# A change to a kernel

A Trainium2 kernel in Tile. Each change is traced through the code before it is run; then its result is given, and at the end why.

## The inputs

From the reference program:

~~~python
D_MODEL = 1024
BATCH = 1
SEQ = 256
DEPTH = 2
N_A = DEPTH // 2
N_B = DEPTH - N_A
N_HEADS = 8
HEAD_DIM = D_MODEL // (2 * N_HEADS)
V_DIM = 2 * HEAD_DIM
CONV_WIDTH = 3
N_GROUPS = 4
EXPERTS_PER_GROUP = 4
N_EXPERTS = N_GROUPS * EXPERTS_PER_GROUP
TOP_K = 2
D_EXPERT = D_MODEL // 2
Q_BLOCK = 128
EPS = 1e-6
NEG_INF = -1e30
kernel_name = "yoco_shortconv_diffattn_hmoe_adaln"
_drawn_inputs = setup_inputs
def setup_inputs(seed: int = 0) -> dict:
    key = jax.random.key(seed)
    ks = iter(jax.random.split(key, 40))
    D = D_MODEL
    f32 = jnp.float32
    def nrm(shape, s):
        return jax.random.normal(next(ks), shape, f32) * s
    return {
        "x": nrm((BATCH, SEQ, D), 1.0),
        "c": nrm((BATCH, D), 1.0),
        "mod_w": nrm((DEPTH, D, 6 * D), 0.5 * D ** -0.5),
        "mod_b": nrm((DEPTH, 6 * D), 0.02),
        "norm_mix_g": 1.0 + nrm((DEPTH, D), 0.02),
        "norm_ffn_g": 1.0 + nrm((DEPTH, D), 0.02),
        "conv_in_w": nrm((N_A, D, 3 * D), D ** -0.5),
        "conv_w": nrm((N_A, CONV_WIDTH, D), CONV_WIDTH ** -0.5),
        "conv_b": nrm((N_A, D), 0.02),
        "conv_out_w": nrm((N_A, D, D), D ** -0.5),
        "kv_mod_w": nrm((D, 2 * D), 0.5 * D ** -0.5),
        "kv_mod_b": nrm((2 * D,), 0.02),
        "kv_norm_g": 1.0 + nrm((D,), 0.02),
        "kv_w": nrm((D, 2 * D), D ** -0.5),
        "q_w": nrm((N_B, D, D), D ** -0.5),
        "lam_q1": nrm((N_B, HEAD_DIM), 0.1),
        "lam_k1": nrm((N_B, HEAD_DIM), 0.1),
        "lam_q2": nrm((N_B, HEAD_DIM), 0.1),
        "lam_k2": nrm((N_B, HEAD_DIM), 0.1),
        "subln_g": 1.0 + nrm((N_B, V_DIM), 0.02),
        "o_w": nrm((N_B, D, D), D ** -0.5),
        "router_group_w": nrm((DEPTH, D, N_GROUPS), D ** -0.5),
        "router_group_b": nrm((DEPTH, N_GROUPS), 0.01),
        "router_exp_w": nrm((DEPTH, D, N_EXPERTS), D ** -0.5),
        "router_exp_b": nrm((DEPTH, N_EXPERTS), 0.01),
        "exp_w1": nrm((DEPTH, N_EXPERTS, D, D_EXPERT), D ** -0.5),
        "exp_w3": nrm((DEPTH, N_EXPERTS, D, D_EXPERT), D ** -0.5),
        "exp_w2": nrm((DEPTH, N_EXPERTS, D_EXPERT, D), D_EXPERT ** -0.5),
        "final_norm_g": 1.0 + nrm((D,), 0.02),
    }
def setup_inputs(seed=0):
    import zlib
    import numpy as np
    out = dict(_drawn_inputs(seed))
    spreads = {}
    factors = {'norm_mix_g': 3.212,
     'norm_ffn_g': 3.769,
     'conv_b': 6.073,
     'kv_mod_b': 5.704,
     'kv_norm_g': 8.0,
     'lam_q1': 4.506,
     'lam_k1': 5.762,
     'lam_q2': 4.751,
     'lam_k2': 8.0,
     'subln_g': 7.807,
     'router_group_b': 6.49,
     'router_exp_b': 7.587,
     'final_norm_g': 2.743}
    for name, (base, spread) in spreads.items():
        noise = np.random.default_rng([zlib.crc32(name.encode()), seed]).standard_normal(out[name].shape)
        drawn = base * np.exp(spread * noise) if base else spread * noise
        out[name] = __import__('jax').numpy.asarray(drawn.astype(out[name].dtype))
    for name, factor in factors.items():
        out[name] = (out[name] * factor).astype(out[name].dtype)
    return out
~~~

## The kernel

This version passes the check below. Parts that the changes do not touch are left out, as marked.

~~~python
import math
from contextlib import ExitStack
import concourse.bass as bass
import concourse.tile as tile
from concourse import mybir
from concourse._compat import with_exitstack
from concourse.masks import make_identity
F32 = mybir.dt.float32
FR = mybir.dt.float32r
BF16 = mybir.dt.bfloat16
I32 = mybir.dt.int32
ALU = mybir.AluOpType
AF = mybir.ActivationFunctionType
AX = mybir.AxisListType
PSUM = bass.MemoryType.PSUM
D = 1024
S = 256
K = 8
NH = 8
NE = 16
CAP = 64
EPS = 1e-6
LAMBDA_INIT = 0.8 - 0.6 * math.exp(-0.3)
NW = 15
NT = 11
LA = 3
OV = 3, 6
@with_exitstack
def tile_yoco_trunk(ctx: ExitStack, tc: tile.TileContext,
                    x, c, mod_w, mod_b, norm_mix_g, norm_ffn_g, conv_in_w, conv_w, conv_b,
                    conv_out_w, kv_mod_w, kv_mod_b, kv_norm_g, kv_w, q_w, lam_q1, lam_k1,
                    lam_q2, lam_k2, subln_g, o_w, router_group_w, router_group_b,
                    router_exp_w, router_exp_b, exp_w1, exp_w3, exp_w2, final_norm_g, out):
    nc = tc.nc
    PE, V, A, G = nc.tensor, nc.vector, nc.scalar, nc.gpsimd
    const = ctx.enter_context(tc.tile_pool(name="const", bufs=1))
    wp = ctx.enter_context(tc.tile_pool(name="wp", bufs=NW))
    bigp = ctx.enter_context(tc.tile_pool(name="bigp", bufs=4))
    rowp = ctx.enter_context(tc.tile_pool(name="rowp", bufs=2))
    p2k = ctx.enter_context(tc.tile_pool(name="p2k", bufs=NT))
    p1 = ctx.enter_context(tc.tile_pool(name="p1", bufs=1))
    sm = ctx.enter_context(tc.tile_pool(name="sm", bufs=1))
    acc = ctx.enter_context(tc.tile_pool(name="acc", bufs=8, space=PSUM))
    ctx.enter_context(tc.manual_schedule())
    def ps(name):
        return acc.tile([128, 512], F32, name=name, tag="acc")
    def hi_part(hi, a):
        A.activation(hi, a, AF.Copy)
    def lo_part(eng, lo, a, hi):
        eng.tensor_tensor(lo, a, hi.bitcast(F32), op=ALU.subtract)
    def t2k(name, dt=F32, n=512):
        return p2k.tile([128, n], dt, name=name, tag="t2k")
    def pk(w):
        return w.rearrange("(p k) f -> p k f", p=128)
    def kp(w):
        return w.rearrange("(k p) f -> p k f", p=128)
    def half(h):
        return slice(512 * h, 512 * h + 512)
    stream = []
    def add(*ks, n=2):
        for i in range(n):
            for key, src in ks:
                m = src.shape[1] // n
                stream.append((key, i * m, src[:, i * m:i * m + m]))
    def mod_chunk(l, v, h):
        add((("mod", l, v, h), pk(mod_w[l][:, half(2 * v + h)])))
    def pair(l, n, last=False):
        es = (2 * n, 2 * n + 1)
        add(*((("w1", l, e), pk(exp_w1[l, e])) for e in es))
        add(*((("w3", l, e), pk(exp_w3[l, e])) for e in es), n=4 if last else 2)
        if last:
            for h in range(2):
                add(*((("w2", l, e, h), pk(exp_w2[l, e])[:, :, half(h)]) for e in es), n=2 + 2 * h)
        else:
            add(*((("w2", l, e), pk(exp_w2[l, e])) for e in es))
    for v in range(2):
        for h in range(2):
            mod_chunk(0, v, h)
    CIN = [(blk, j) for j in range(2) for blk in "cvb"]
# ... lines 80 to 91 left out
    for h in range(4):
        add((("kv", h), pk(kv_w[:, half(h)])))
        if h < 2:
            mod_chunk(1, 0, h)
            if h == 1:
                mod_chunk(1, 1, 0)
        else:
            mod_chunk(1, (1, 2)[h - 2], (1, 0)[h - 2])
    for h, vs in enumerate((((2, 1),), ((3, 0), (3, 1)))):
# ... lines 101 to 110 left out
    where, size, tiles = {}, {}, {}
    for i, (key, k0, src) in enumerate(stream):
        where[key, k0] = i
        size[key] = src.shape[1]
    nxt = [0]
    part = [None, 2048]
    def upto(n):
        while nxt[0] < min(n, len(stream)):
            key, k0, src = stream[nxt[0]]
            kn, fn = src.shape[1:]
            if kn * fn < 2048:
                if part[1] == 2048:
                    part[:] = [wp.tile([128, 2048], F32, name="w"), 0]
                w = part[0][:, part[1]:part[1] + kn * fn].rearrange("p (n f) -> p n f", n=kn)
                part[1] += kn * fn
            else:
                w = wp.tile([128, kn, fn], F32, name="w")
            nc.sync.dma_start(w, src)
            tiles[key, k0] = w
            nxt[0] += 1
    def W(key, k, n=1):
        k0 = k - k % size[key]
        upto(where[key, k0] + 1)
        w = tiles[key, k0]
        return w[:, k - k0, :] if n == 1 else w[:, k - k0:k - k0 + n, :]
    prepared, order = {}, []
    def prepare(n):
        while len(prepared) < min(n, len(order)):
            kk = order[len(prepared)]
            w = W(*kk)
            hi, lo = t2k("whi", FR), t2k("wlo", FR)
            hi_part(hi, w)
            lo_part(V if kk[1] % 4 == 1 and kk[0] not in (("q", 1), ("o", 0), ("o", 1)) else G, lo, w, hi)
            prepared[kk] = hi, lo
    def parts(key, k):
        prepare(order.index((key, k)) + LA)
        return prepared[key, k]
    class Proj:
        def __init__(self, key, xh, xl, across, name):
            self.key, self.xh, self.xl, self.across = key, xh, xl, across
            self.p = [ps(name), ps(name)]
            if across:
                for p in self.p:
                    PE.matmul(p, lhsT=zero.to_broadcast([128, 128]), rhs=zero.to_broadcast([128, 512]),
                              start=True, stop=False)
        def step(self, k, tts=(0, 1)):
            wh, wl = parts(self.key, k)
            xh, xl = self.xh(k), self.xl(k)
            for i, (w, x) in enumerate(((wh, xh), (wh, xl), (wl, xh))):
                first, last = k + i == 0, k + i == K + 1
                if self.across:
                    for b in range(4):
                        PE.matmul(self.p[b // 2][:, 256 * (b % 2):256 * (b % 2) + 256],
                                  lhsT=w[:, 128 * b:128 * b + 128], rhs=x,
                                  start=False, stop=last and b % 2 == 1)
                else:
                    for tt in tts:
                        PE.matmul(self.p[tt], lhsT=x[:, 128 * tt:128 * tt + 128], rhs=w,
                                  start=first, stop=last)
    xs = const.tile([128, 2, D], F32, name="xs")
    for tt in range(2):
        nc.sync.dma_start(xs[:, tt], x[0, 128 * tt:128 * tt + 128, :])
    R = const.tile([42, 512], F32, name="R")
# ... lines 174 to 185 left out
    ident = const.tile([128, 128], F32, name="ident")
    make_identity(nc, ident)
    neghalf = const.tile([128, 16], F32, name="neghalf")
    G.memset(neghalf, -0.5)
    sel4 = const.tile([128, 1], F32, name="sel4")
# ... lines 191 to 193 left out
    zero = const.tile([128, 1], BF16, name="zero")
    G.memset(zero, 0.0)
    ones = const.tile([128, 128], F32, name="ones")
    G.memset(ones, 1.0)
    iot = const.tile([128, 128], F32, name="iot")
    G.iota(iot, pattern=[[1, 128]], base=0, channel_multiplier=0,
           allow_small_or_imprecise_dtypes=True)
    tri = const.tile([128, 128], F32, name="tri")
# ... lines 202 to 204 left out
    low4 = const.tile([128, 4, 4], F32, name="low4")
# ... lines 206 to 208 left out
    tmp = wp.tile([128, 2048], F32, name="w")
# ... lines 210 to 217 left out
    rb = const.tile([128, 2, 20], F32, name="rb")
# ... lines 219 to 230 left out
    Rc = const.tile([128, K, 21], F32, name="Rc")
    V.tensor_copy(Rc, pcol[:, 0:21 * K].rearrange("p (k v) -> p k v", k=K))
    cact = const.tile([128, K], F32, name="cact")
    A.activation(cact, Rc[:, :, 20], AF.Silu)
    def gemv_pe(key):
        p = ps("pg")
        for i in range(2):
            for j in range(4):
                PE.matmul(p[32 * j:32 * j + 32], lhsT=cact[:, 4 * i + j:4 * i + j + 1].to_broadcast([128, 32]), rhs=W(key, 4 * i + j),
                          start=i == 0, stop=i == 1)
        g = t2k("gsb")
        A.activation(g, p, AF.Copy)
        return g, sel4
    def gemv_v(key):
        g = t2k("gsb")
        def op(k):
            if k == 0:
                V.tensor_scalar(g, W(key, 0), cact[:, 0:1], None, op0=ALU.mult)
            else:
                V.scalar_tensor_tensor(g, W(key, k), cact[:, k:k + 1], g, op0=ALU.mult, op1=ALU.add)
        def add_bias(r):
            V.scalar_tensor_tensor(g[0:42], R, ident[0:42, r:r + 1], g[0:42], op0=ALU.mult, op1=ALU.add)
        return g, ones[:, 0:1], op, add_bias
    waiting, running, ready = [], [], []
    def step(n):
        for _ in range(n):
# ... lines 257 to 271 left out
    def finish(age=0):
        while ready and ready[0][1] >= age:
            ready.pop(0)[0].finish()
    def tick(n):
        step(n)
        for t in ready:
            t[1] += 1
        finish(3)
    class Cols:
        def __init__(self, keys):
            self.keys, self.pc = list(keys), None
            self.part = []
        def next_key(self):
            return self.keys[len(self.part)]
        def finish(self):
            if self.pc is None:
                self.pc = sm.tile([128, K], F32, name="pcs", bufs=4)
                self.h = 0
            g, s = self.part[self.h]
            p = ps("pc")
            rng = slice(64 * self.h, 64 * self.h + 64)
            for k in range(K):
                PE.matmul(p[rng, k:k + 1], lhsT=g[:, k::8], rhs=s, start=True, stop=True)
            V.tensor_copy(self.pc[rng], p[rng, 0:K])
            self.h += 1
    class Row:
        def __init__(self, l, v):
            self.l, self.v = l, v
            self.row = rowp.tile([128, D], F32, name="row")
            self.part, self.h = [], 0
        def next_key(self):
            return "mod", self.l, self.v, len(self.part)
        def bias(self, h):
            return 12 * self.l + 2 * self.v + h
        def finish(self):
            g, s = self.part[self.h]
            p = ps("pr")
            if s is sel4:
                row_bias(p, self.bias(self.h), start=True, stop=False)
            PE.matmul(p, lhsT=s.to_broadcast([128, 128]), rhs=g, start=s is not sel4, stop=True)
            A.activation(self.row[:, half(self.h)], p, AF.Copy)
            self.h += 1
    def pe_start(task):
        task.part.append(gemv_pe(task.next_key()))
    def at_once(task):
        pe_start(task)
        task.finish()
    def mod_cols(l, v):
        return Cols([("mod", l, v, h) for h in range(2)])
    def shift_scale(prefix, csh, csc, v, gidx):
        sh = const.tile([128, K], F32, name=prefix + "sh")
        V.tensor_add(sh, csh.pc, Rc[:, :, v])
        gsc = const.tile([128, K], F32, name=prefix + "gs")
        V.scalar_tensor_tensor(gsc, csc.pc, 1.0, Rc[:, :, v + 1], op0=ALU.add, op1=ALU.add)
        V.tensor_mul(gsc, gsc, Rc[:, :, gidx])
        return sh, gsc
    def row_bias(p, r, **kw):
        PE.matmul(p, lhsT=ident[0:42, r:r + 1].to_broadcast([42, 128]), rhs=R, **kw)
    class Norm:
        def __init__(self):
            self.ss = sm.tile([128, 2, 2], F32, name="ss", bufs=2)
        def square(self, tt, h):
            A.activation(t2k("sq"), xs[:, tt, half(h)], AF.Square, accum_out=self.ss[:, tt, h:h + 1])
        def rstd(self):
            ms = sm.tile([128, 2], F32, name="ms", bufs=2)
            V.tensor_add(ms, self.ss[:, :, 0], self.ss[:, :, 1])
            V.tensor_scalar(ms, ms, 1.0 / D, EPS, op0=ALU.mult, op1=ALU.add)
            rstd = sm.tile([128, 2], F32, name="rstd", bufs=2)
            G.tensor_tensor(rstd, ms, neghalf[:, 0:2], op=ALU.pow)
            return rstd
        def apply(self):
            rstd = self.rstd()
            xn = bigp.tile([128, 2, D], F32, name="xn", tag="big")
            V.tensor_scalar(xn[:, 0], xs[:, 0], rstd[:, 0:1], None, op0=ALU.mult)
            A.activation(xn[:, 1], xs[:, 1], AF.Copy, scale=rstd[:, 1:2])
            return xn
    def transposed(xn, k2):
        p = ps("ph")
        for kk in range(2):
            for tt in range(2):
                PE.transpose(p[:, 256 * kk + 128 * tt:256 * kk + 128 * tt + 128],
                             xn[:, tt, 2 * k2 + kk::8], ident)
        return p
    def pairs(p):
        return p.rearrange("p (k t) -> p k t", k=2)
    def modulate(h, mod, k, on_v, src=None):
        sh, gsc = mod
        src = h if src is None else src
        if on_v:
            V.tensor_scalar(h, src, gsc[:, k:k + 1], sh[:, k:k + 1], op0=ALU.mult, op1=ALU.add)
        else:
            A.activation(h, src, AF.Identity, scale=gsc[:, k:k + 1], bias=sh[:, k:k + 1])
    def split(xh, xl, x, eng):
        hi_part(xh, x)
        lo_part(eng, xl, x, xh)
    def route(l, hT, fill):
        lp = ps("lp")
        for i in range(2):
            for j in range(4):
                PE.matmul(lp[32 * j:32 * j + 32, 0:S], lhsT=rw[:, l, 4 * i + j, :],
                          rhs=hT[:, 4 * i + j, :], start=i == 0, stop=i == 1)
        lq = p2k.tile([128, S], F32, name="lq", tag="t2k")
        V.tensor_copy(lq, lp[:, 0:S])
        lt = ps("lt")
        for tt in range(2):
            PE.transpose(lt[:, 128 * tt:128 * tt + 128], lq[:, 128 * tt:128 * tt + 128], ident)
        fill()
        lg = sm.tile([128, 2, 20], F32, name="lg")
        V.tensor_reduce(lg, lt[:, 0:S].rearrange("p (t j n) -> p t n j", t=2, j=4)[:, :, 0:20],
                        axis=AX.X, op=ALU.add)
        V.tensor_add(lg, lg, rb[:, None, l, :].to_broadcast([128, 2, 20]))
        r4 = lg.rearrange("p t (g e) -> p (t g) e", e=4)
        b4 = [128, 10, 4, 4]
        mine, other = r4[:, :, :, None].to_broadcast(b4), r4[:, :, None, :].to_broadcast(b4)
        ahead = p1.tile(b4, F32, name="ahead", tag="ohc", bufs=4)
        tie = p1.tile(b4, F32, name="tie", tag="ohc", bufs=4)
        V.tensor_tensor(ahead, other, mine, op=ALU.is_gt)
        V.tensor_tensor(tie, other, mine, op=ALU.is_equal)
        V.tensor_mul(tie, tie, low4[:, None, :, :].to_broadcast(b4))
        V.tensor_add(ahead, ahead, tie)
        rank = sm.tile([128, 2, 20], F32, name="rank")
        V.tensor_reduce(rank.rearrange("p t (g e) -> p (t g) e", e=4), ahead, axis=AX.X, op=ALU.add)
        ohg = sm.tile([128, 2, 4], F32, name="ohg")
        V.tensor_scalar(ohg, rank[:, :, 0:4], 1.0, None, op0=ALU.is_lt)
        sel = sm.tile([128, 3, NE], F32, name="sel")
        for t in range(2):
            V.scalar_tensor_tensor(sel[:, t].rearrange("p (g e) -> p g e", g=4),
                                   rank[:, t, 4:20].rearrange("p (g e) -> p g e", g=4), 2.0,
                                   ohg[:, t, :, None].to_broadcast([128, 4, 4]),
                                   op0=ALU.is_lt, op1=ALU.mult)
        pp = ps("pp")
        PE.matmul(pp[:, 0:32], lhsT=tri, rhs=sel[:, 0:2].rearrange("p t e -> p (t e)"),
                  start=True, stop=False)
        PE.matmul(pp[:, 16:32], lhsT=ones, rhs=sel[:, 0], start=False, stop=True)
        fill()
        m5 = sm.tile([128, 10, 1], F32, name="m5")
        V.tensor_reduce(m5, r4, axis=AX.X, op=ALU.max)
        ex = sm.tile([128, 2, 20], F32, name="ex")
        e4 = ex.rearrange("p t (g e) -> p (t g) e", e=4)
        V.tensor_sub(e4, r4, m5.to_broadcast([128, 10, 4]))
        A.activation(ex, ex, AF.Exp)
        if l == 0:
            A.activation(lsum, lsum, AF.Exp)
        posm = sm.tile([128, 2, NE], F32, name="posm")
        V.scalar_tensor_tensor(posm.rearrange("p t e -> p (t e)"), pp[:, 0:32], 1.0,
                               sel[:, 0:2].rearrange("p t e -> p (t e)"), op0=ALU.add, op1=ALU.mult)
        V.tensor_scalar(posm, posm, -1.0, None, op0=ALU.add)
        G.tensor_tensor(sel[:, 2], sel[:, 0], sel[:, 1], op=ALU.add)
        def weights():
            V.scalar_tensor_tensor(ex[:, :, 4:20], rank[:, :, 4:20], 2.0, ex[:, :, 4:20],
                                   op0=ALU.is_lt, op1=ALU.mult)
            den = sm.tile([128, 2, 5], F32, name="den")
            V.tensor_reduce(den.rearrange("p t g -> p (t g)"), e4, axis=AX.X, op=ALU.add)
            V.reciprocal(den, den)
            V.tensor_mul(ohg, ohg, den[:, :, 1:5])
            V.tensor_mul(ohg, ohg, den[:, :, 0:1].to_broadcast([128, 2, 4]))
            comb = sm.tile([128, 2, NE], F32, name="comb")
            c4 = [128, 2, 4, 4]
            V.tensor_mul(comb.rearrange("p t (g e) -> p t g e", g=4),
                         ex[:, :, 4:20].rearrange("p t (g e) -> p t g e", g=4),
                         ohg[:, :, :, None].to_broadcast(c4))
            return comb
        return posm, weights, sel[:, 2]
    def most(tot):
        pp = ps("pp")
        PE.matmul(pp[:, 0:16], lhsT=ones, rhs=tot, start=True, stop=True)
        cnt = sm.tile([128, 1], F32, name="cnt")
        V.tensor_reduce(cnt, pp[:, 0:16], axis=AX.X, op=ALU.max)
        cnti = sm.tile([128, 1], I32, name="cnti")
        V.tensor_copy(cnti, cnt)
        return cnti
    class Gather:
        def __init__(self, m, xhl, posm, comb, mod):
            self.m, self.xhl, self.comb, self.mod = m, xhl, comb, mod
            self.oh = p1.tile([128, 2, 4, CAP], FR, name="ohe")
            for tt in range(2):
                V.tensor_tensor(self.oh[:, tt], iot[:, None, 0:CAP].to_broadcast([128, 4, CAP]),
                                posm[:, tt, 4 * m:4 * m + 4][:, :, None].to_broadcast([128, 4, CAP]),
                                op=ALU.is_equal)
            self.xg = bigp.tile([128, K, 4 * CAP], F32, name="xg", tag="big")
        def part(self, k4):
            for k2 in range(2 * k4, 2 * k4 + 2):
                p = ps("pgx")
                for kk in range(2):
                    k, i = 2 * k2 + kk, 0
                    for tt in range(2):
                        for x in self.xhl:
                            PE.matmul(p[:, 256 * kk:256 * kk + 256], lhsT=x[:, tt, k::8],
                                      rhs=self.oh[:, tt].rearrange("p e s -> p (e s)"),
                                      start=i == 0, stop=i == 3)
                            i += 1
                for kk in range(2):
                    k = 2 * k2 + kk
                    modulate(self.xg[:, k], self.mod, k, kk == 0, p[:, 256 * kk:256 * kk + 256])
        def back(self):
            oh = self.oh.bitcast(F32)
            self.st = p2k.tile([128, 2, S], FR, name="sct", tag="t2k")
            self.cs = sm.tile([128, 2], F32, name="cs", bufs=2)
            p, pc = ps("psc"), ps("pcs")
            for i in range(2):
                o = [oh[:, tt, 2 * i:2 * i + 2].rearrange("p e s -> p (e s)") for tt in range(2)]
                for tt in range(2):
                    PE.transpose(p[:, 256 * i + 128 * tt:256 * i + 128 * tt + 128], o[tt], ident)
                e = 4 * self.m + 2 * i
                for tt in range(2):
                    PE.matmul(pc[:, 2 * i:2 * i + 2], lhsT=o[tt], rhs=self.comb[0][:, tt, e:e + 2],
                              start=tt == 0, stop=tt == 1)
            A.activation(self.st, p.rearrange("p (i t) -> p i t", i=2), AF.Copy)
            for i in range(2):
                r = slice(64 * i, 64 * i + 64)
                A.activation(self.cs[r], pc[r, i:4:2], AF.Copy)
    def moe_up(l, n, xg, nm, mid=None):
        es = (2 * n, 2 * n + 1)
        p = ps("p" + nm)
        for k in range(K):
            for i in range(2):
                c = 64 * (2 * (n % 2) + i)
                PE.matmul(p[64 * i:64 * i + 64], lhsT=xg[:, k, c:c + 64],
                          rhs=W((nm, l, es[i]), k), start=k == 0, stop=k == K - 1)
            if k == 3 and mid is not None:
                mid()
        return p
    def moe_hid(pw1, pw3):
        s = t2k("silu")
        A.activation(s, pw1, AF.Silu)
        V.tensor_mul(s, s, pw3)
        return s
    def moe_hid_T(hid):
        p = ps("pht")
        for k in range(4):
            PE.transpose(p[:, 128 * k:128 * k + 128], hid[:, k::4], ident)
        hT = p2k.tile([128, 4, 128], F32, name="hidT", tag="t2k")
        A.activation(hT, p.rearrange("p (k s) -> p k s", k=4), AF.Copy)
        return hT
    def moe_down(l, n, hT, cs, row, st):
        es = (2 * n, 2 * n + 1)
        ys = []
        py = [ps("py") for _ in range(2)]
        last = l == 1 and n == 7
        for h, k in [(h, k) for h in range(2) for k in range(4)]:
            for i in range(2):
                w = W(("w2", l, es[i], h), k) if last else W(("w2", l, es[i]), k)[:, half(h)]
                PE.matmul(py[h][64 * i:64 * i + 64], lhsT=hT[:, k, 64 * i:64 * i + 64],
                          rhs=w, start=k == 0, stop=k == 3)
            if last and (h, k) == (1, 1):
                moe_scatter(ys, st, then1, (0,))
            if k == 3:
                y = t2k("y")
                V.scalar_tensor_tensor(y, py[h], cs[:, n % 2:n % 2 + 1], row[:, half(h)],
                                       op0=ALU.mult, op1=ALU.mult)
                if n == 7:
                    ys.append((y,))
                else:
                    ys.append((t2k("yh", FR), t2k("yl", FR)))
                    split(*ys[h], y, G)
        return ys, st
    def moe_scatter(ys, st, then=None, hs=(0, 1)):
        for h in hs:
            for tt in range(2):
                p = ps("psx")
                sel = st[:, 128 * tt:128 * tt + 128]
                if len(ys[h]) == 1:
                    PE.matmul(p, lhsT=sel.bitcast(F32), rhs=ys[h][0], start=True, stop=True)
                else:
                    for i, v in enumerate(ys[h]):
                        PE.matmul(p, lhsT=sel, rhs=v, start=i == 0, stop=i == 1)
                V.tensor_add(xs[:, tt, half(h)], xs[:, tt, half(h)], p)
                if then is not None:
                    then(tt, h)
    def moe_overflow(l, xhl, posm, comb, cnti, sh, gsc, row):
        v = nc.values_load(cnti[0:1, 0:1], min_val=0, max_val=S)
        with tc.If(v > CAP):
            with tc.For_i(0, NE, 1) as ei:
                pc = sm.tile([128, 2, 1], F32, name="ovp")
                cc = sm.tile([128, 2, 1], F32, name="ovc")
                V.tensor_copy(pc, posm[:, :, bass.ds(ei, 1)])
                V.tensor_copy(cc, comb[:, :, bass.ds(ei, 1)])
                pb = sm.tile([128, 2, 1], F32, name="ovb")
                oh = p1.tile([128, 2, 128], FR, name="ovo", tag="ohe")
                sc = p1.tile([128, 2, 128], F32, name="ovs", tag="ohc", bufs=4)
                xg = wp.tile([128, K, 128], F32, name="w")
                st = p2k.tile([128, S], F32, name="ovst", tag="t2k")
                wt = wp.tile([128, 2 * D], F32, name="w")
                wt2 = wp.tile([128, D], F32, name="w")
                shd = p2k.tile([128, 2, 128], F32, name="ovsl", tag="t2k")
                s, hd = shd[:, 0], shd[:, 1]
                y = t2k("ovy0"), t2k("ovy1")
                for b in range(2):
                    lo = CAP + 128 * b
                    V.tensor_scalar(pb, pc, float(-lo), None, op0=ALU.add)
                    for tt in range(2):
                        V.tensor_scalar(oh[:, tt], iot[:, 0:128], pb[:, tt], None, op0=ALU.is_equal)
                        V.tensor_scalar(sc[:, tt], oh[:, tt].bitcast(F32), cc[:, tt], None, op0=ALU.mult)
                    for k4 in range(2):
                        p = ps("ovg")
                        for kk in range(4):
                            for i, a in enumerate(xhl):
                                for tt in range(2):
                                    PE.matmul(p[:, 128 * kk:128 * kk + 128],
                                              lhsT=a[:, tt, 4 * k4 + kk::8], rhs=oh[:, tt],
                                              start=i + tt == 0, stop=i + tt == 2)
                        for kk in range(4):
                            k = 4 * k4 + kk
                            V.tensor_scalar(xg[:, k], p[:, 128 * kk:128 * kk + 128],
                                            gsc[:, k:k + 1], sh[:, k:k + 1],
                                            op0=ALU.mult, op1=ALU.add)
                    p = ps("ovt")
                    for tt in range(2):
                        PE.transpose(p[:, 128 * tt:128 * tt + 128], sc[:, tt], ident)
                    V.tensor_copy(st, p[:, 0:S])
                    py = [ps("ovy"), ps("ovy")]
                    for fb in range(4):
                        fs = slice(128 * fb, 128 * fb + 128)
                        w1 = wt[:, 0:D].rearrange("p (k f) -> p k f", k=K)
                        w3 = wt[:, D:2 * D].rearrange("p (k f) -> p k f", k=K)
                        w2 = wt2
                        nc.sync.dma_start(w1, exp_w1[l, bass.ds(ei, 1), :, fs].rearrange(
                            "e (p k) f -> p (e k) f", p=128))
                        nc.sync.dma_start(w3, exp_w3[l, bass.ds(ei, 1), :, fs].rearrange(
                            "e (p k) f -> p (e k) f", p=128))
                        nc.sync.dma_start(w2, exp_w2[l, bass.ds(ei, 1), fs, :].rearrange(
                            "e p f -> p (e f)"))
                        p = ps("ovh")
                        for j, w in enumerate((w1, w3)):
                            for k in range(K):
                                PE.matmul(p[:, 128 * j:128 * j + 128], lhsT=w[:, k, :],
                                          rhs=xg[:, k, :], start=k == 0, stop=k == K - 1)
                        A.activation(s, p[:, 0:128], AF.Silu)
                        V.tensor_mul(hd, s, p[:, 128:256])
                        for h in range(2):
                            PE.matmul(py[h], lhsT=hd, rhs=w2[:, half(h)],
                                      start=fb == 0, stop=fb == 3)
                    for h in range(2):
                        V.tensor_mul(y[h], py[h], row[:, half(h)])
                    for h in range(2):
                        for tt in range(2):
                            p = ps("ovsx")
                            PE.matmul(p, lhsT=st[:, 128 * tt:128 * tt + 128], rhs=y[h],
                                      start=True, stop=True)
                            V.tensor_add(xs[:, tt, half(h)], xs[:, tt, half(h)], p)
    def moe(l, norm, sh, gsc, row, fill, then):
        xn = norm.apply()
        fill()
        hT = bigp.tile([128, K, S], F32, name="hT", tag="big")
        for k2 in range(K // 2):
            p = transposed(xn, k2)
            for kk in range(2):
                modulate(hT[:, 2 * k2 + kk], (sh, gsc), 2 * k2 + kk, kk == 0, p[:, 256 * kk:256 * kk + 256])
        xhl = [bigp.tile([128, 2, D], FR, name=n, tag="big") for n in ("xh", "xl")]
        for h in range(2):
            split(*(v[:, :, half(h)] for v in xhl), xn[:, :, half(h)], G)
        posm, comb, tot = route(l, hT, fill)
        comb = [comb]
        gs = {}
        def gather(n, stage):
            if n > 6:
                return
            if stage == 0:
                gs[n] = gs[n + 1] = Gather(n // 2, xhl, posm, comb, (sh, gsc))
            gs[n].part(stage)
        def rest():
            gather(0, 1)
            comb[0] = comb[0]()
        gather(0, 0)
        late = None
        for n in range(8):
            last = l == 1 and n == 7
            if last:
                upto(len(stream))
            g = gs[n]
            pw1 = moe_up(l, n, g.xg, "w1", rest if n == 0 else None)
            if n in (5, 6):
                fill()
            if last and late is not None:
                moe_scatter(*late)
            pw3 = moe_up(l, n, g.xg, "w3")
            hid = moe_hid(pw1, pw3)
            if late is not None and not last:
                moe_scatter(*late)
            if n == 0:
                fill()
                g.back()
            hT = moe_hid_T(hid)
            gather(n - n % 2 + 2, n % 2)
            late = moe_down(l, n, hT, g.cs, row, g.st[:, n % 2])
            if n % 2 and n < 7:
                gs[n + 1].back()
            if n == max(0, OV[l] - 2):
                cnti = most(tot)
            if l == 0 and n == 7:
                prepare(len(prepared) + 3)
            if n == OV[l]:
                moe_scatter(*late)
                late = None
                upto(len(stream) if l else where[("w1", l, 2 * n + 2), 0] + NW - 3)
                moe_overflow(l, xhl, posm, comb[0], cnti, sh, gsc, row)
        moe_scatter(*late, then, (1,) if l == 1 else (0, 1))
    norm = Norm()
    for tt in range(2):
        for h in range(2):
            norm.square(tt, h)
    xn = norm.apply()
    hT = bigp.tile([128, K, S], F32, name="hT", tag="big")
    for k2 in range(K // 2):
        A.activation(hT[:, 2 * k2:2 * k2 + 2], pairs(transposed(xn, k2)), AF.Copy)
    csh, csc = mod_cols(0, 0), mod_cols(0, 1)
    for t in (csh, csc):
        for _ in range(2):
            at_once(t)
    order.extend((("cin", *c), k) for c in CIN for k in range(K))
    order.extend((("cout", h), k) for h in range(2) for k in range(K))
    prepare(2)
    amod = shift_scale("a0", csh, csc, 0, 14)
    hTh, hTl = (bigp.tile([128, K, S], FR, name=n, tag="big") for n in ("hTh", "hTl"))
    for k in range(0, K + 2, 2):
        if k < K:
            for kk in (k, k + 1):
                modulate(hT[:, kk], amod, kk, True)
            hi_part(hTh[:, k:k + 2], hT[:, k:k + 2])
        if k > 0:
            lo_part(V, hTl[:, k - 2:k], hT[:, k - 2:k], hTh[:, k - 2:k])
    rw = const.tile([128, 2, K, 32], F32, name="rw")
    G.memset(rw, 0.0)
# ... lines 695 to 697 left out
    lsum = const.tile([128, 2], F32, name="lsum")
    V.tensor_mul(lamv[:, 0:4:2], lamv[:, 0:4:2], lamv[:, 1:4:2])
    V.tensor_reduce(lsum, lamv[:, 0:4:2], axis=AX.X, op=ALU.add)
    pcv = ps("pcv")
    PE.transpose(pcv[:, 0:33], C33, ident[0:33, 0:33])
    cw = const.tile([128, 33], F32, name="cw")
# ... lines 704 to 706 left out
    waiting.extend(t for t in (rowa, csh, csc) for _ in range(2))
    yT = bigp.tile([128, K, S], F32, name="yT", tag="big")
    yTh, yTl = hTh, hTl
    for i, (blk, j) in enumerate(CIN):
        if blk == "c":
            czs = bigp.tile([128, 2, 4, S], F32, name="czs", tag="big")
            cs, zs = czs[:, 0], czs[:, 1]
        pr = Proj(("cin", blk, j), lambda k: hTh[:, k], lambda k: hTl[:, k], True, "pci")
        for k in range(K):
# ... lines 716 to 719 left out
        for b2 in range(2):
            pv = pr.p[b2].rearrange("p (b t) -> p b t", b=2)
            bs = slice(2 * b2, 2 * b2 + 2)
            if blk == "c":
                A.activation(cs[:, bs], pv, AF.Copy)
            elif blk == "v":
                V.tensor_mul(zs[:, bs], pv, cs[:, bs])
                for b in (2 * b2, 2 * b2 + 1):
                    ch = 4 * j + b
                    zc = cs[:, b]
                    V.tensor_scalar(zc, zs[:, b], cw[:, 16 + ch:17 + ch],
                                    cw[:, 24 + ch:25 + ch], op0=ALU.mult, op1=ALU.add)
                    for d in (1, 2):
                        t = 2 - d
                        V.scalar_tensor_tensor(zc[:, d:S], zs[:, b, 0:S - d], cw[:, 8 * t + ch:8 * t + ch + 1],
                                               zc[:, d:S], op0=ALU.mult, op1=ALU.add)
            else:
                V.tensor_mul(yT[:, 4 * j + 2 * b2:4 * j + 2 * b2 + 2], pv, cs[:, bs])
    for k in (4, 6):
        split(yTh[:, k:k + 2], yTl[:, k:k + 2], yT[:, k:k + 2], V)
    def residual(p, row, norm, tt, h):
        t = t2k("t")
        V.tensor_mul(t, p, row.row[:, half(h)])
        (V if h else G).tensor_tensor(xs[:, tt, half(h)], xs[:, tt, half(h)], t, op=ALU.add)
        norm.square(tt, h)
    step(100)
    finish()
    sh, gsc = shift_scale("f0", csh, csc, 3, 16)
    rowf = Row(0, 5)
    waiting.append(rowf)
# ... lines 750 to 755 left out
        for tt in range(2):
# ... lines 757 to 763 left out
    def fill0():
        if fl:
            fl.pop(0)()
# ... lines 767 to 770 left out
    order.extend((("o", h), k) for h in range(2) for k in range(6, 8))
    moe(0, norm, sh, gsc, rowf.row, fill0, normB.square)
    xn = normB.apply()
    hh, hl = (bigp.tile([128, K, S], FR, name=n, tag="big") for n in ("hh", "hl"))
    qh = wp.tile([128, K, S], F32, name="w")
    ph = [transposed(xn, k2) for k2 in range(K // 2)]
    kvh = []
    for k2 in range(K // 2 + 1):
        if k2 < K // 2:
            kvh.append(pairs(t2k("kvh")))
            for kk in range(2):
                modulate(kvh[k2][:, kk], kvmod, 2 * k2 + kk, True, ph[k2][:, 256 * kk:256 * kk + 256])
            hi_part(hh[:, 2 * k2:2 * k2 + 2], kvh[k2])
        if k2 > 0:
            ks = slice(2 * k2 - 2, 2 * k2)
            lo_part(V, hl[:, ks], kvh[k2 - 1], hh[:, ks])
    kT = bigp.tile([128, NH, S], F32, name="kT", tag="big")
    vv = bigp.tile([128, 2, D], F32, name="vv", tag="big")
    scratch = wp.tile([128, 2048], F32, name="w")
# ... lines 790 to 799 left out
    waiting.extend(t for t in (csh, csc, rowa, fsh) for _ in range(2))
    for j in range(4):
        pr = Proj(("kv", j), lambda k: hh[:, k], lambda k: hl[:, k], j < 2, "pkv")
        for k in range(K):
            pr.step(k)
            tick(1 + k % 2 if j < 3 else 1)
            if j == 0 and k < K // 2:
                A.activation(qh[:, 2 * k:2 * k + 2], pairs(ph[k]), AF.Copy)
            if (j, k) == (3, 0):
                while len(csc.part) < 2:
                    step(1)
                finish()
                qmod = shift_scale("a1", csh, csc, 6, 15)
                for kk in range(K):
                    modulate(qh[:, kk], qmod, kk, kk % 3 != 2)
            if j == 3:
# ... lines 816 to 827 left out
    nlam = sm.tile([128, 1], F32, name="nlam")
    V.scalar_tensor_tensor(nlam, lsum[:, 1:2], -LAMBDA_INIT, lsum[:, 0:1], op0=ALU.add, op1=ALU.subtract)
    subc = sm.tile([128, 1], F32, name="subc")
    V.tensor_scalar(subc, cw[:, 32:33], 1.0 - LAMBDA_INIT, None, op0=ALU.mult)
    qT = wp.tile([128, NH, S], F32, name="w")
# ... lines 833 to 835 left out
    def q_chunk(j):
        return Proj(("q", j), lambda k: hh[:, k], lambda k: hl[:, k], True, "pq")
    def q_done(j, pr):
        for u in range(2):
            h = 4 * j + 2 * u
            A.activation(qT[:, h:h + 2], pr.p[u].rearrange("p (b t) -> p b t", b=2), AF.Copy)
    biases = {}
    def head_bias(h):
        biases[h] = p1.tile([128, S], F32, name="bias", tag="ohc", bufs=4)
        G.tensor_scalar(biases[h], dist, 2.0 ** (-8.0 * (h + 1) / NH), None, op0=ALU.mult)
    def scores(h):
        scs[h] = ps("psc0"), ps("psc1")
        for qb in (1, 0):
            for i, p in enumerate(scs[h]):
                PE.matmul(p[:, cols[qb]], lhsT=qT[64 * i:64 * i + 64, h, 128 * qb:128 * qb + 128],
                          rhs=kT[64 * i:64 * i + 64, h, 0:128 * (qb + 1)], start=True, stop=True)
    def biased(h):
        pr = prb[:, h % 2]
        st = sts[h] = sm.tile([128, 4, 4], F32, name="sms", bufs=4)
        for qb in (1, 0):
            for i, p in enumerate(scs[h]):
                V.tensor_tensor_reduce(pr[:, i, cols[qb]], p[:, cols[qb]], biases[h][:, S - 128 * (qb + 1):S],
                                       scale=0.125, scalar=-3.0e38, op0=ALU.add, op1=ALU.max,
                                       accum_out=st[:, 0, 2 * qb + i:2 * qb + i + 1])
        V.tensor_scalar(st[:, 1], st[:, 0], -1.0, None, op0=ALU.mult)
    def exps(h):
        pr, st = prb[:, h % 2], sts[h]
        for qb in (1, 0):
            for i in range(2):
                c = 2 * qb + i
                A.activation(pr[:, i, cols[qb]], pr[:, i, cols[qb]], AF.Exp, bias=st[:, 1, c:c + 1],
                             accum_out=st[:, 2, c:c + 1])
    def combine(h):
        pr, st = prb[:, h % 2], sts[h]
        V.reciprocal(st[:, 3], st[:, 2])
        V.scalar_tensor_tensor(st[:, 1, 0:2], st[:, 3, 1:4:2], nlam, st[:, 2, 0:4:2], op0=ALU.mult, op1=ALU.mult)
        for qb in (1, 0):
            V.scalar_tensor_tensor(pr[:, 0, cols[qb]], pr[:, 1, cols[qb]], st[:, 1, qb:qb + 1],
                                   pr[:, 0, cols[qb]], op0=ALU.mult, op1=ALU.add)
    def probs_T(h):
        p = ps("paT")
        for b in range(3):
            PE.transpose(p[:, 128 * b:128 * b + 128], prb[:, h % 2, 0, 128 * b:128 * b + 128], ident)
        aT = p2k.tile([128, 3, 128], F32, name="aT", tag="t2k")
        A.activation(aT, p[:, 0:384].rearrange("p (b q) -> p b q", b=3), AF.Copy)
        aTs[h] = aT
    def attend(h):
        aT = aTs[h]
        po = pos[h] = ps("poo")
        hs = slice(128 * h, 128 * h + 128)
        PE.matmul(po[:, 0:128], lhsT=aT[:, 2], rhs=vv[:, 0, hs], start=True, stop=True)
        PE.matmul(po[:, 128:256], lhsT=aT[:, 0], rhs=vv[:, 0, hs], start=True, stop=False)
        PE.matmul(po[:, 128:256], lhsT=aT[:, 1], rhs=vv[:, 1, hs], start=False, stop=True)
        o = ons[h] = p1.tile([128, 2, 128], F32, name="on", tag="ohc", bufs=4)
        for t in range(2):
            A.activation(o[:, t], po[:, 128 * t:128 * t + 128], AF.Square,
                         scale=sts[h][:, 3, 2 * t:2 * t + 1], accum_out=sts[h][:, 0, t:t + 1])
    def head_rstd(h):
        st = sts[h]
        V.tensor_scalar(st[:, 0, 0:2], st[:, 0, 0:2], 1.0 / 128, EPS, op0=ALU.mult, op1=ALU.add)
        G.tensor_tensor(st[:, 1, 2:4], st[:, 0, 0:2], neghalf[:, 0:2], op=ALU.pow)
        G.tensor_tensor(st[:, 0, 2:4], st[:, 1, 2:4], st[:, 3, 0:4:2], op=ALU.mult)
    def head_norm(h):
        for t in range(2):
            A.activation(ons[h][:, t], pos[h][:, 128 * t:128 * t + 128], AF.Copy,
                         scale=sts[h][:, 0, 2 + t:3 + t])
    def head_T(h):
        p = ps("pot")
        for t in range(2):
            PE.transpose(p[:, 128 * t:128 * t + 128], ons[h][:, t], ident)
        V.tensor_scalar(oT[:, h], p[:, 0:S], subc, None, op0=ALU.mult)
    def head_hi(h):
        hi_part(oTh[:, h], oT[:, h])
    def head_lo(h):
        lo_part(V, oTl[:, h], oT[:, h], oTh[:, h])
    def when(f, h):
        if 0 <= h < NH:
            f(h)
# ... lines 914 to 956 left out
    sh, gsc = shift_scale("f1", fsh, fsc, 9, 17)
    for h in range(2):
        for tt in range(2):
# ... lines 960 to 963 left out
    frow = rowp.tile([128, D], F32, name="row")
    def final_row(h):
        p = ps("pf")
        row_bias(p, 38 + h, start=True, stop=True)
        A.activation(frow[:, half(h)], p, AF.Copy)
    fl1 = [lambda: (pe_start(rowf), pe_start(rowf)), rowf.finish, lambda: None, rowf.finish,
           lambda: final_row(0), lambda: final_row(1)]
    def fill1():
        if fl1:
            fl1.pop(0)()
    ss = sm.tile([128, 2, 2], F32, name="ss", bufs=2)
    ms = sm.tile([128, 2], F32, name="ms", bufs=2)
    def then1(tt, h):
# ... lines 977 to 982 left out
        rstd = sm.tile([128, 2], F32, name="rstd", bufs=2)
# ... lines 984 to 988 left out
        o = bigp.tile([128, 2, D], F32, name="xo", tag="big")
# ... lines 990 to 996 left out
_INS = ['x', 'c', 'mod_w', 'mod_b', 'norm_mix_g', 'norm_ffn_g', 'conv_in_w', 'conv_w', 'conv_b',
# ... lines 998 to 1000 left out
_OUTS = [((1, 256, 1024), 'float32')]
def kernel(**inputs):
# ... lines 1003 to 1009 left out
    for name in _INS:
        a = _np.ascontiguousarray(inputs[name])
        arrays[f"in_{name}_dram"] = a
        args.append(nc.dram_tensor(f"in_{name}_dram", a.shape, _mybir.dt.from_np(a.dtype),
                                   kind="ExternalInput").ap())
    for i, (shape, dtype) in enumerate(_OUTS):
        args.append(nc.dram_tensor(f"out_{i}_dram", shape, _mybir.dt.from_np(_np.dtype(dtype)),
# ... lines 1017 to 1022 left out
~~~

## The check

Each version is built for the chip and then run in the instruction-level simulator with its race detector on. The run must end, and the outputs must be finite and agree with the reference within bounds. A version can fail by a data race, a semaphore race, a deadlock, NaN or inf, wrong values, a read of memory that it has not written, or a refusal by the build. The simulator fills memory that was never written with NaN and refuses most reads of bytes that still belong to an earlier tile. Tile gives a tile its slot at its first write; tiles of one tag take their slots in the order in which the code first writes them, while other ready work may be reordered; a deadlock over slots is found when the kernel is built.

## Change 1, to the kernel above

~~~diff
--- before.py
+++ after.py
@@ -21,7 +21,7 @@
 CAP = 64
 EPS = 1e-6
 LAMBDA_INIT = 0.8 - 0.6 * math.exp(-0.3)
-NW = 15
+NW = 14
 NT = 11
 LA = 3
 OV = 3, 6
@@ -35,7 +35,7 @@
     PE, V, A, G = nc.tensor, nc.vector, nc.scalar, nc.gpsimd
     const = ctx.enter_context(tc.tile_pool(name="const", bufs=1))
     wp = ctx.enter_context(tc.tile_pool(name="wp", bufs=NW))
-    bigp = ctx.enter_context(tc.tile_pool(name="bigp", bufs=4))
+    bigp = ctx.enter_context(tc.tile_pool(name="bigp", bufs=5))
     rowp = ctx.enter_context(tc.tile_pool(name="rowp", bufs=2))
     p2k = ctx.enter_context(tc.tile_pool(name="p2k", bufs=NT))
     p1 = ctx.enter_context(tc.tile_pool(name="p1", bufs=1))
@@ -443,43 +443,40 @@
     class Gather:
         def __init__(self, m, xhl, posm, comb, mod):
             self.m, self.xhl, self.comb, self.mod = m, xhl, comb, mod
-            self.oh = p1.tile([128, 2, 4, CAP], FR, name="ohe")
+            self.oh = p1.tile([128, 2, 8, CAP], FR, name="ohe")
             for tt in range(2):
-                V.tensor_tensor(self.oh[:, tt], iot[:, None, 0:CAP].to_broadcast([128, 4, CAP]),
-                                posm[:, tt, 4 * m:4 * m + 4][:, :, None].to_broadcast([128, 4, CAP]),
+                V.tensor_tensor(self.oh[:, tt], iot[:, None, 0:CAP].to_broadcast([128, 8, CAP]),
+                                posm[:, tt, 8 * m:8 * m + 8][:, :, None].to_broadcast([128, 8, CAP]),
                                 op=ALU.is_equal)
-            self.xg = bigp.tile([128, K, 4 * CAP], F32, name="xg", tag="big")
-        def part(self, k4):
-            for k2 in range(2 * k4, 2 * k4 + 2):
-                p = ps("pgx")
-                for kk in range(2):
-                    k, i = 2 * k2 + kk, 0
-                    for tt in range(2):
-                        for x in self.xhl:
-                            PE.matmul(p[:, 256 * kk:256 * kk + 256], lhsT=x[:, tt, k::8],
-                                      rhs=self.oh[:, tt].rearrange("p e s -> p (e s)"),
-                                      start=i == 0, stop=i == 3)
-                            i += 1
-                for kk in range(2):
-                    k = 2 * k2 + kk
-                    modulate(self.xg[:, k], self.mod, k, kk == 0, p[:, 256 * kk:256 * kk + 256])
-        def back(self):
+            self.xg = [bigp.tile([128, K, 4 * CAP], F32, name="xg", tag="big") for _ in range(2)]
+        def part(self, k0, n):
+            for k in range(k0, k0 + n):
+                p, i = ps("pgx"), 0
+                for tt in range(2):
+                    for x in self.xhl:
+                        PE.matmul(p, lhsT=x[:, tt, k::8], rhs=self.oh[:, tt].rearrange("p e s -> p (e s)"),
+                                  start=i == 0, stop=i == 3)
+                        i += 1
+                for q in range(2):
+                    modulate(self.xg[q][:, k], self.mod, k, q == 0, p[:, 256 * q:256 * q + 256])
+        def back(self, q):
             oh = self.oh.bitcast(F32)
-            self.st = p2k.tile([128, 2, S], FR, name="sct", tag="t2k")
-            self.cs = sm.tile([128, 2], F32, name="cs", bufs=2)
+            st = p2k.tile([128, 2, S], FR, name="sct", tag="t2k")
+            cs = sm.tile([128, 2], F32, name="cs", bufs=2)
             p, pc = ps("psc"), ps("pcs")
             for i in range(2):
-                o = [oh[:, tt, 2 * i:2 * i + 2].rearrange("p e s -> p (e s)") for tt in range(2)]
+                o = [oh[:, tt, 4 * q + 2 * i:4 * q + 2 * i + 2].rearrange("p e s -> p (e s)") for tt in range(2)]
                 for tt in range(2):
                     PE.transpose(p[:, 256 * i + 128 * tt:256 * i + 128 * tt + 128], o[tt], ident)
-                e = 4 * self.m + 2 * i
+                e = 8 * self.m + 4 * q + 2 * i
                 for tt in range(2):
                     PE.matmul(pc[:, 2 * i:2 * i + 2], lhsT=o[tt], rhs=self.comb[0][:, tt, e:e + 2],
                               start=tt == 0, stop=tt == 1)
-            A.activation(self.st, p.rearrange("p (i t) -> p i t", i=2), AF.Copy)
+            A.activation(st, p.rearrange("p (i t) -> p i t", i=2), AF.Copy)
             for i in range(2):
                 r = slice(64 * i, 64 * i + 64)
-                A.activation(self.cs[r], pc[r, i:4:2], AF.Copy)
+                A.activation(cs[r], pc[r, i:4:2], AF.Copy)
+            return st, cs
     def moe_up(l, n, xg, nm, mid=None):
         es = (2 * n, 2 * n + 1)
         p = ps("p" + nm)
@@ -623,39 +620,38 @@
         posm, comb, tot = route(l, hT, fill)
         comb = [comb]
         gs = {}
-        def gather(n, stage):
-            if n > 6:
-                return
-            if stage == 0:
-                gs[n] = gs[n + 1] = Gather(n // 2, xhl, posm, comb, (sh, gsc))
-            gs[n].part(stage)
+        def gather(m, k0, n):
+            if k0 == 0:
+                gs[m] = Gather(m, xhl, posm, comb, (sh, gsc))
+            gs[m].part(k0, n)
         def rest():
-            gather(0, 1)
+            gather(0, 4, 4)
             comb[0] = comb[0]()
-        gather(0, 0)
+        gather(0, 0, 4)
         late = None
         for n in range(8):
             last = l == 1 and n == 7
             if last:
                 upto(len(stream))
-            g = gs[n]
-            pw1 = moe_up(l, n, g.xg, "w1", rest if n == 0 else None)
+            g, q = gs[n // 4], n // 2 % 2
+            pw1 = moe_up(l, n, g.xg[q], "w1", rest if n == 0 else None)
             if n in (5, 6):
                 fill()
             if last and late is not None:
                 moe_scatter(*late)
-            pw3 = moe_up(l, n, g.xg, "w3")
+            pw3 = moe_up(l, n, g.xg[q], "w3")
             hid = moe_hid(pw1, pw3)
             if late is not None and not last:
                 moe_scatter(*late)
             if n == 0:
                 fill()
-                g.back()
+                st, cs = g.back(0)
             hT = moe_hid_T(hid)
-            gather(n - n % 2 + 2, n % 2)
-            late = moe_down(l, n, hT, g.cs, row, g.st[:, n % 2])
+            if n in (2, 3):
+                gather(1, 4 * (n - 2), 4)
+            late = moe_down(l, n, hT, cs, row, st[:, n % 2])
             if n % 2 and n < 7:
-                gs[n + 1].back()
+                st, cs = gs[(n + 1) // 4].back((n + 1) // 2 % 2)
             if n == max(0, OV[l] - 2):
                 cnti = most(tot)
             if l == 0 and n == 7:
~~~

### Trace

1. The hunks in order.
- `NW` 15 to 14: tag "w" of `wp` loses one 8 KiB slot; the `upto(... + NW - 3)` lookahead before the layer-0 overflow drops from 12 to 11.
- `bigp` 4 to 5 slots of tag "big", 8 KiB each.
- `Gather.__init__`: `oh` (tag "ohe", `p1`, bufs=1) grows to [128, 2, 8, 64] FR; `xg` becomes two "big" tiles [128, 8, 256].
- `part(k0, n)`: one full PSUM bank per k, moving width 512, two `modulate` reads per bank.
- `back(q)`: reads `oh` experts 4q..4q+3 and returns `st`, `cs`.
- `moe`: two gathers per layer instead of four; gather 1 is issued at n = 2 and 3; `back` is called at n = 0, 1, 3, 5.

2. Indices. `g, q = gs[n // 4], n // 2 % 2`; n = 0,1 use gather 0 with q = 0, n = 2,3 gather 0 with q = 1, n = 4,5 gather 1 with q = 0, n = 6,7 gather 1 with q = 1. `oh[:, tt]` flattened is 8 × 64 = 512 columns, so `p[:, 256*q:...]` holds experts 8m+4q..8m+4q+3. In `moe_up`, `c = 64 * (2 * (n % 2) + i)` picks local expert 2(n%2)+i; for n = 3 that is 4+2+i = 6, 7 = `es`. For n = 6: 8+4+0+i = 12, 13, again `es`. In `back`, `e = 8*m + 4*q + 2*i` matches the `oh` slice `4*q + 2*i`. The mapping holds. The matmul output is 512 fp32, exactly one bank, with `start=i == 0` on the first of four.

3. Who writes `xg` before `moe_up` reads it? `gather(0, 0, 4)` writes k 0..3 of both halves; `rest` runs at `k == 3` of the w1 pass of n = 0 and writes k 4..7 before k = 4 is read. Gather 1 gets k 0..3 at n = 2 and k 4..7 at n = 3, and is first read at n = 4. All eight k are written first.

4. Slots of tag "big", five. At `gather(0, 0, 4)`: `xn`, `hT`, `xh`, `xl` exist. `xn` is last read by `split`, `hT` by the matmuls in `route`; both readers precede the gather. Live after that: `xh`, `xl`, and `xg[0]`, `xg[1]` of gather 0, four in all. At n = 2, gather 1's `xg[0]` takes the fifth slot; its `xg[1]` needs the slot of gather 0's `xg[0]`, last read by `moe_up` w3 at n = 1, earlier in the code. Gather 0's `xg[1]` stays until n = 3. The peak is five, which fits.

5. Tag "ohe", one slot: `p1 = ... tile_pool(name="p1", bufs=1)`, and `self.oh = p1.tile(..., name="ohe")` passes no `bufs`. Question: does every read of gather 0's `oh` precede the first write of gather 1's `oh`? Readers of gather 0's `oh`: `part` at the start and in `rest` (n = 0); `g.back(0)` at n = 0; and `gs[(n + 1) // 4].back((n + 1) // 2 % 2)` at n = 1, which is `gs[0].back(1)`. At n = 3 the call is `gs[1].back(0)`, at n = 5 `gs[1].back(1)`. The last reader of the first `oh` sits at the end of n = 1; the second is first written by `gather(1, 0, 4)` at n = 2. This order closes the question.

6. The same tag is used in `moe_overflow`: `oh = p1.tile([128, 2, 128], FR, name="ovo", tag="ohe")`. In the old code with `OV = 3, 6`, layer 0 at n = 3 ran `gather(4, 1)` and then `gs[4].back()` ahead of `if n == OV[l]`, so that `oh` had no reader left; the next `Gather` was built at n = 4, after the overflow block. Question: is this still so in the new code?

7. Layer 0, n = 3, in code order: `gather(1, 4, 4)` reads gather 1's `oh`; `moe_down`; `gs[1].back(0)` reads it; `n == OV[0]` holds, so `moe_scatter`, `upto`, and `moe_overflow` follow. Inside `tc.If(v > CAP)` and `For_i`, `V.tensor_scalar(oh[:, tt], iot[:, 0:128], pb[:, tt], ...)` first writes "ovo" and needs the only "ohe" slot. That slot belongs to `gs[1].oh`, which has one more reader: at n = 5, `n % 2 and n < 7` gives `gs[6 // 4].back(6 // 2 % 2)` = `gs[1].back(1)`, whose `PE.transpose(..., o[tt], ident)` and `PE.matmul(pc..., lhsT=o[tt], ...)` read `oh` experts 4..7 to produce `st` and `cs` for n = 6, 7.

8. Can that reader run before the block? It stands after the `If` in a kernel under `tc.manual_schedule()`, and the conditional block is scheduled as one unit that outside instructions cannot interleave with. The slot is released only after `back(1)` at n = 5, which comes after the block, while the block cannot complete its write of "ovo" until the slot is released. This is a cycle over a slot. It does not depend on whether `v > CAP` at run time, since slots are assigned at build. Hoisting would need `back(1)` to be lifted above the `If` against the written order, and no printed line requests that.

9. Layer 1, `OV[1] = 6`: the last reader `gs[1].back(1)` at n = 5 precedes the overflow at n = 6, so the slot is free there. Only layer 0 has the conflict.

10. `st` and `cs` lifetimes: `cs` has bufs=2; the `cs` from n = 1 is last read by `moe_down` at n = 3, before the one from n = 5 is written. `late` keeps its own `st[:, n % 2]` view, so rebinding the name loses nothing.

11. Tag "w" at the layer-0 overflow: 14 slots, 11 prefetched chunks from `("w1", 0, 8)` onward, and `xg`, `wt`, `wt2` inside the block make 14; chunks of pair 3 are released after `moe_down` at n = 3. The margin equals the old one, 15 − 12 = 3. Which other "w" tiles stay live in the attention phase (`qh`, `scratch`, `qT`) depends on lines left out, so the effect of 14 slots there is not traced.

12. SBUF per partition: `wp` −8192 bytes, `bigp` +8192, "ohe" from 2 × 4 × 64 × 4 = 2048 to 4096 bytes, net +2048. The known pools are `wp` 114688, `bigp` 40960, `rowp` 8192, `p2k` 22528, "ohe" 4096, "ohc" 4096 (four of at most 1024), `xs` 8192, `R` 2048, `rw` 2048, four [128,128] constants 2048: 208896 bytes, against about 208 KiB = 212992 usable per the Trainium skill, "SBUF — State Buffer". That leaves about 4,000 bytes for `Rc` (672), `rb`, `low4` and the other small constants, the shift/scale columns, `sm` (roughly 1.9 KiB) and tiles in omitted lines. The total cannot be closed; a refusal for space is possible.

13. PSUM reads in `part`: V reads `p[:, 0:256]` and A reads `p[:, 256:512]` of one bank; Tile's bank tracker serializes two engines on the same bank within one tile, which orders them.

14. Weighing. The slot cycle on "ohe" in layer 0 follows from printed lines on every schedule that keeps the written order: `gs[1].oh` is read at n = 5, and the overflow block at n = 3 needs its slot. A space overflow from the extra 2048 bytes is only possible. The forecast is a deadlock over slots, found at build.

Verdict before the run: it deadlocks (chance of passing: 6 in 100).

### Result

The version deadlocked.

~~~text
DeadlockException: Deadlock detected!
Tile ovo_2443 (needed by I-2425, BassTileConditionalBlock from kernel.py::540) is waiting for a slot of tag 'ohe' of pool 'p1' (bufs=1); all of that tag's slots are held by ohe_2145.
If the tiles on a line above must be live at the same time, raise bufs= for their tag or give some of them another tag.
  line 1014, in kernel: with _tile.TileContext(nc) as tc:
~~~

## Trying a fix

Steps 7 and 8 found this: ovo_2443 is the overflow mask, I-2425 the conditional block, and ohe_2145 gather 1's mask, holding the only "ohe" slot (bufs=1) until back(1) at n = 5. The mask needs another tag; "ohc" has four 1024-byte slots. Pair 7's 12 "w" tiles plus three overflow tiles also exceed NW = 14.

~~~diff
--- before.py
+++ after.py
@@ -545,5 +545,5 @@
                 V.tensor_copy(cc, comb[:, :, bass.ds(ei, 1)])
                 pb = sm.tile([128, 2, 1], F32, name="ovb")
-                oh = p1.tile([128, 2, 128], FR, name="ovo", tag="ohe")
+                oh = p1.tile([128, 2, 128], FR, name="ovo", tag="ohc", bufs=4)
                 sc = p1.tile([128, 2, 128], F32, name="ovs", tag="ohc", bufs=4)
                 xg = wp.tile([128, K, 128], F32, name="w")
@@ -660,5 +660,5 @@
                 moe_scatter(*late)
                 late = None
-                upto(len(stream) if l else where[("w1", l, 2 * n + 2), 0] + NW - 3)
+                upto(len(stream) - 4 if l else where[("w1", l, 2 * n + 2), 0] + NW - 3)
                 moe_overflow(l, xhl, posm, comb[0], cnti, sh, gsc, row)
         moe_scatter(*late, then, (1,) if l == 1 else (0, 1))
~~~

The overflow then uses two of four "ohc" slots, with route's "ahead" and "tie" already dead. In layer 1, leaving out the last four 512-element w2 chunks leaves 11 weight tiles, so three more make 14; n = 7 fetches the rest. Neither edit adds space. Remaining risks are the 2048 bytes the change added, which step 12 could not close, and left-out uses of "w" or "big". A pass is more likely than not. Chance of passing: 82 in 100.

The patched version passed the check.

The run, in the simulator and not on a chip, confirms that the two edits together pass. It does not show that the "w" edit was needed, since no run tested either hunk alone. The patch cures the slot cycle and keeps the change whole. It gives up part of a prefetch: in layer 1 the last four w2 chunks, one tile, are requested after the overflow block instead of before it. The layer-0 lookahead already fits, 11 + 3 = 14.

## Why change 1 failed

A slot is freed only after its tile's last reader, `tc.manual_schedule()` keeps the written order on each engine, and the `If` block is scheduled as one unit, so it cannot wait for a slot that only later instructions release. The message names the block that waits and the tile that holds the slot; the code shows that this tile's last reader, `back(1)` at n = 5, stands after the block. Before the change, `gs[n + 1].back()` at n = 3 was the last reader of the gather's mask, ahead of the block, and the next `Gather` came at n = 4.

By the code's count, the same rule holds for tag "w" in layer 1: tiles loaded before the block and read after it, plus the block's own, must fit in `NW`. The original 15 slots held them exactly. No run shown reports this second shortage.

On a chip. The build stops while the instructions are being ordered, so no program exists and nothing reaches a chip.

The trace in hindsight. Steps 7 and 8 decided it, and they hold. The SBUF doubt of step 12 is settled: the patched version keeps `NW = 14`, five "big" slots and the 4096-byte "ohe" tile, and it builds. Step 11 left open the effect of 14 slots of tag "w" in the attention phase; the patched version leaves that phase unchanged, and its pass settles this. Step 11 did not count the layer-1 overflow, where `upto(len(stream))` loads the last pair, 4 + 4 + 2 + 2 = 12 tiles by `pair` with `last=True`.

To carry over. When a change lengthens the life of a tile, list every other tile of its tag, including those inside `tc.If` blocks. Check that each first write finds a free slot, or one whose holder has its last reader earlier; with `bufs=1` under `tc.manual_schedule()`, the last reader of each tile should precede the first write of the next one. When a change lowers a tag's slot count, recount at every such block the tiles held across it plus the block's own.
